# A change to a kernel

A Trainium2 kernel in raw Bass. Each change is traced through the code before it is run; then its result is given, and at the end why.

## The inputs

From the reference program:

~~~python
D_MODEL = 1024
BATCH = 1
SEQ = 512
DEPTH = 1
CHUNK = 64
Q_BLOCK = 128
SB_HEADS = 8
SB_HD = 64
SB_DIM = SB_HEADS * SB_HD
ML_HEADS = 4
ML_HD = 128
ML_DIM = ML_HEADS * ML_HD
CONV_W = 4
MEM_LEN = 256
MEM_HEADS = 4
MEM_HD = 128
MEM_DIM = MEM_HEADS * MEM_HD
N_BRANCH = 3
N_KEYS = 128
N_EXPERTS = N_KEYS * N_KEYS
PEER_HEADS = 8
PEER_QDIM = 256
PEER_HALF = PEER_QDIM // 2
PEER_TOPK = 16
PEER_BLOCK = 128
EPS = 1e-6
IN_COLS = 3 * SB_DIM + 3 * ML_DIM + 2 * ML_HEADS + ML_DIM + MEM_DIM + N_BRANCH * D_MODEL
kernel_name = "hybrid_stickbreak_mlstm_memxattn_peer"
_drawn_inputs = setup_inputs
def setup_inputs(seed: int = 0) -> dict:
    key = jax.random.key(seed)
    ks = jax.random.split(key, 26)
    def nrm(k, shape, scale):
        return jax.random.normal(k, shape, jnp.float32) * scale
    L = DEPTH
    return {
        "x": nrm(ks[0], (BATCH, SEQ, D_MODEL), 1.0),
        "mem": nrm(ks[1], (BATCH, MEM_LEN, D_MODEL), 1.0),
        "g_mix": 1.0 + nrm(ks[2], (L, D_MODEL), 0.1),
        "w_in": nrm(ks[3], (L, D_MODEL, IN_COLS), D_MODEL ** -0.5),
        "b_igate": nrm(ks[4], (L, ML_HEADS), 0.1),
        "b_fgate": 3.0 + nrm(ks[5], (L, ML_HEADS), 0.5),
        "conv_w": nrm(ks[6], (L, CONV_W, 2 * ML_DIM), 0.5),
        "conv_b": nrm(ks[7], (L, 2 * ML_DIM), 0.02),
        "ml_norm_g": 1.0 + nrm(ks[8], (L, ML_HD), 0.1),
        "mem_norm_g": 1.0 + nrm(ks[9], (L, D_MODEL), 0.1),
        "w_mem_kv": nrm(ks[10], (L, D_MODEL, 2 * MEM_DIM), D_MODEL ** -0.5),
        "q_norm_g": 1.0 + nrm(ks[11], (L, MEM_HD), 0.1),
        "k_norm_g": 1.0 + nrm(ks[12], (L, MEM_HD), 0.1),
        "w_sb_o": nrm(ks[13], (L, SB_DIM, D_MODEL), SB_DIM ** -0.5),
        "w_ml_o": nrm(ks[14], (L, ML_DIM, D_MODEL), ML_DIM ** -0.5),
        "w_mem_o": nrm(ks[15], (L, MEM_DIM, D_MODEL), MEM_DIM ** -0.5),
        "b_gate": nrm(ks[16], (L, N_BRANCH * D_MODEL), 0.1),
        "w_out": nrm(ks[17], (L, D_MODEL, D_MODEL), D_MODEL ** -0.5),
        "g_ffn": 1.0 + nrm(ks[18], (L, D_MODEL), 0.1),
        "w_peer_q": nrm(ks[19], (L, D_MODEL, PEER_HEADS * PEER_QDIM), D_MODEL ** -0.5),
        "peer_k1": nrm(ks[20], (L, PEER_HEADS, N_KEYS, PEER_HALF), PEER_HALF ** -0.5),
        "peer_k2": nrm(ks[21], (L, PEER_HEADS, N_KEYS, PEER_HALF), PEER_HALF ** -0.5),
        "peer_u": nrm(ks[22], (L, N_EXPERTS, D_MODEL), D_MODEL ** -0.5),
        "peer_v": nrm(ks[23], (L, N_EXPERTS, D_MODEL), 0.5),
    }
def setup_inputs(seed=0):
    import zlib
    import numpy as np
    out = dict(_drawn_inputs(seed))
    spreads = {}
    factors = {'b_igate': 64.0, 'conv_b': 3.348, 'q_norm_g': 3.16, 'k_norm_g': 3.259}
    for name, (base, spread) in spreads.items():
        noise = np.random.default_rng([zlib.crc32(name.encode()), seed]).standard_normal(out[name].shape)
        drawn = base * np.exp(spread * noise) if base else spread * noise
        out[name] = __import__('jax').numpy.asarray(drawn.astype(out[name].dtype))
    for name, factor in factors.items():
        out[name] = (out[name] * factor).astype(out[name].dtype)
    return out
~~~

## The kernel

This version passes the check below. Parts that the changes do not touch are left out, as marked.

~~~python
from contextlib import ExitStack
import concourse.bass as bass
import numpy as np
from concourse import mybir
F32 = mybir.dt.float32
F32R = mybir.dt.float32r
BF16 = mybir.dt.bfloat16
U32 = mybir.dt.uint32
ALU = mybir.AluOpType
ACT = mybir.ActivationFunctionType
AX = mybir.AxisListType
P = 128
T = 512
TT = T // P
D = 1024
KD = D // P
MEM = 256
MT = MEM // P
SBH, SBD = 8, 64
MLH = 4
NH = 4
HD = 128
BANK = 512
CAUSAL_AT = [0, 512, 1024, 896]
# ... lines 25 to 30 left out
NEG = -3.0e38
GT = 8
PAIR = 2
# ... lines 34 to 39 stand in the diff
N_GATE = N_TOP + PER_BLOCK * (NBLK // 4)
PAIRS = SBH // 2
MASKED = -1.0e30
EARLY = (N_GATE + 8, N_GATE + 12, N_GATE + 16)
SPREAD = 128.0
KEEP = 1.0 - 1.0 / SPREAD
I_T, I_IF, I_N, I_KV, I_G, I_BR, I_OUT, I_PQ = 0, 16, 17, 33, 41, 65, 77, 85
ITEMS = 101
# ... lines 48 to 54 stand in the diff
    if n in KV_AT:
        n = I_KV + KV_AT.index(n)
    elif I_KV <= n < I_G + GATES_IN_KV:
        n = I_G + (n - I_KV - 2) // 3
    return n + 1 if n > I_IF else n
EXP_AFTER, TURN_AFTER = (10, 20, 31, 44), (20, 33, 45, 52)
C_MIX, C_MEM, C_FFN, C_BGATE, C_CONVW, C_CONVB, C_MLG, C_QG, C_KG, NCOLS = 0, 8, 16, 24, 48, 80, 88, 89, 90, 91
def at_least(eng, sem, value):
    if isinstance(value, int) and value <= 0:
        return
    eng.wait_ge(sem, value)
def build(nc, A, out, gates_dram, pre_dram, acts_dram):
    ctx = ExitStack()
    with ctx:
        def sb(name, cols, dt=F32, rows=P):
            return ctx.enter_context(nc.sbuf_tensor(name, [rows, cols], dt))
        def sem(name):
            return ctx.enter_context(nc.semaphore(name))
        ident = sb("ident", P)
# ... lines 74 to 87 left out
        def carve(name, at, size, dt=F32):
            assert at + size <= STORE, (name, at + size)
            with ExitStack() as held:
                if at:
                    held.enter_context(nc.sbuf_tensor("before_" + name, [P, at], F32))
# ... lines 93 to 127 left out
        pre_stage = carve("pre_stage", 5120, 1024)
# ... lines 129 to 166 left out
        xr4 = parts(xT_r, KD, T)
# ... lines 168 to 170 left out
        h3 = h_res.rearrange("p (t d) -> p t d", d=D)
        hs3 = h_scaled.rearrange("p (t d) -> p t d", d=D)
        xa3 = x_again.rearrange("p (t d) -> p t d", d=D)
        raw3 = w_raw.rearrange("p (s c) -> p s c", c=D)
        wr4 = w_r.rearrange("p (s w c) -> p s w c", s=2, w=2)
# ... lines 176 to 200 left out
        r_abs, r_f, r_lf, r_b, r_a, r_max, r_m, r_zero = (row(n) for n in range(8))
        r_all3 = r_all.rearrange("p (h t) -> p h t", t=T)
        S_X, S_Q, S_K, S_ML, S_H = 0, 6, 22, 30, 46
# ... lines 204 to 224 left out
        v2 = [v.rearrange("p (w c) -> p w c", w=2) for v in v_pairs]
        w2 = w_pairs.rearrange("p (s w t) -> p s w t", s=4, w=2)
# ... lines 227 to 233 left out
        iota3 = iota_exp.bitcast(BF16).rearrange("p (k t) -> p k t", t=PAIR)
        ps = ctx.enter_context(nc.psum_tensor("ps", [P, 8 * BANK], F32))
        def bank(b, n=1):
# ... lines 237 to 242 stand in the diff
        squared, rooted, scaled = sem("squared"), sem("rooted"), sem("scaled")
        turned, xT_hi, xT_out, memT_hi, memT_out = (
            sem("turned"), sem("xT_hi"), sem("xT_out"), sem("memT_hi"), sem("memT_out"))
# ... lines 246 to 252 stand in the diff
        pre_stored = [sem(f"pre_stored{s}") for s in range(2)]
        pre_back = [sem(f"pre_back{s}") for s in range(4)]
        y_hi, y_lo, m_hi, m_lo = sem("y_hi"), sem("y_lo"), sem("m_hi"), sem("m_lo")
# ... lines 256 to 284 left out
        x2_made = sem("x2_made")
        u_hi, u_done, gelu_done = sem("u_hi"), sem("u_done"), sem("gelu_done")
        u_lo, u_lo_dve = sem("u_lo"), sem("u_lo_dve")
# ... lines 288 to 294 stand in the diff
                eng.wait_ge(w_lo_dve, made_by_dve + 1)
            elif not isinstance(n, int) or n >= 0:
                eng.wait_ge(w_lo_ready, n + (1 - made_by_dve))
        def wait_low_u(eng, n):
            if isinstance(n, int) and n < N_TOP:
                at_least(eng, u_lo, n + 1)
            else:
                eng.wait_ge(u_lo_dve, n - (N_TOP - 1))
        block = ctx.enter_context(nc.Block())
        @block.gpsimd
        def _(pool):
            pool.memset(ident[:, :], 0.0).then_inc(const_set, 1)
# ... lines 307 to 320 left out
            def keep_causal(buf, done):
# ... lines 322 to 324 left out
                                             fill=0.0, base=0, pattern=[[1, P]], channel_multiplier=-1)
                ins.then_inc(done, 1)
            def low_ws(base, count):
# ... lines 328 to 334 stand in the diff
                    with pool.Fori(0, count // 4) as o:
# ... lines 336 to 342 stand in the diff
            for h in range(MLH):
                pool.wait_ge(e_ready, h + 1)
                keep_causal(ew[h], e_masked)
            low_ws(I_G + 18, I_PQ + 1 - I_G - 18)
            pool.wait_ge(h_normed, 2 * TT)
            low_ws(I_PQ + 1, ITEMS - I_PQ - 1)
            pool.wait_ge(w_lo_ready, ITEMS - len(DVE_LOW))
            pool.iota(iota3, pattern=[[1, NKEYS], [0, PAIR]], base=0, channel_multiplier=0,
                      allow_small_or_imprecise_dtypes=True).then_inc(const_made, 1)
            for n in range(N_TOP):
                pool.wait_ge(u_hi, n + 1)
                pool.tensor_tensor(u2[n % 4][:, 1, :], u_raw[n % 4], u2[n % 4][:, 0, :].bitcast(F32),
                                   ALU.subtract).then_inc(u_lo, 1)
        @block.sync
# ... lines 357 to 363 stand in the diff
            load_item(0, 0)
            sp.dma_start(cols[:, :], A["cols"]).then_inc(params_in, 16)
            sp.dma_start(bif[:, :], A["bif"]).then_inc(params_in, 16)
            for s in range(1, 4):
                load_item(s, s)
# ... lines 369 to 375 stand in the diff
                load_item(I_IF + s, s)
            with sp.Fori((I_IF + 4) // 4, (I_KV - 1) // 4) as i:
                for s in range(4):
                    load_item(i * 4 + s, s, 1)
            sp.wait_ge(rows_made, 1)
            sp.dma_start(acts_dram[0, 0:4, :], r_max).then_inc(max_out, 16)
            loaded = I_KV - 1
            for m in range(24):
# ... lines 384 to 390 left out
                sp.wait_ge(pre_out, m + 1)
                sp.dma_start(pre_dram[m // 2, :, (m % 2) * T:(m % 2 + 1) * T],
                             pre_stage[:, (m % 2) * T:(m % 2 + 1) * T]).then_inc(pre_stored[m % 2], 16)
# ... lines 394 to 431 left out
            sp.wait_ge(item_done, I_OUT)
            for n in range(2):
                load_u(n, n)
            sp.wait_ge(hT_done, KD)
# ... lines 436 to 483 left out
            with sp.Fori(1, NCH // 2 - 1) as j:
                for s in range(2):
                    load_four(j * 2 + s, s)
                    load_g(j * 2 + (s + 2), s)
            load_four(NCH - 2, 0)
# ... lines 489 to 506 stand in the diff
                        pe.wait_ge(landed, k + 1)
                    for ww, wa in PARTS:
                        ins = pe.matmul(bank(b), wr4[:, s, ww, k * P:(k + 1) * P], act[:, wa, k, :],
                                        start=k == 0 and ww + wa == 0, stop=k == KD - 1 and ww == 1)
                ins.then_inc(item_done, 1)
            def n_item(n, s, j, b0, act, tiles, landed=None):
                take_item(n)
                for k in range(2):
                    if landed is not None:
                        pe.wait_ge(landed, (2 * j + k) // 2 + 1)
                    for t in range(tiles):
                        for ww, wa in PARTS:
                            ins = pe.matmul(bank(b0 + t), act[:, wa, 2 * j + k, t * P:(t + 1) * P],
                                            wr4[:, s, ww, k * BANK:(k + 1) * BANK],
                                            start=j == 0 and k == 0 and ww + wa == 0,
                                            stop=j == 3 and k == 1 and ww == 1, skip_group_check=True)
# ... lines 523 to 528 stand in the diff
                    ins = turn(bank(k)[:, i * P:(i + 1) * P], xs3[:, i, k * P:(k + 1) * P])
                    if i == TT - 1:
                        ins.then_inc(turned, 1)
            for n in range(4):
                t_item(n, n % 2, n, xr4, landed=xT_out if n == 0 else None)
            pe.wait_ge(scaled, TT + MT)
            for k in range(KD):
                for i in range(MT):
                    ins = turn(bank(4 + k // 2)[:, (k % 2 * MT + i) * P:(k % 2 * MT + i + 1) * P],
                               mems3[:, i, k * P:(k + 1) * P])
                ins.then_inc(turned, 1)
            with pe.Fori(1, I_IF // 4) as i:
                for s in range(4):
# ... lines 542 to 548 stand in the diff
                elif b == 1:
                    pe.wait_ge(proj_out, I_IF)
                    pe.wait_ge(rows_made, 1)
                elif b >= 2:
                    pe.wait_ge(n_out, (b - 1) * TT)
                for j in range(4):
                    n = I_N + 4 * b + j
# ... lines 556 to 564 stand in the diff
                for j in range(4):
                    n = KV_AT[4 * b + j]
                    n_item(n, n % 2, j, (4, 2)[b], mr4, MT)
# ... lines 568 to 572 left out
            def turn_rows():
                pe.wait_ge(thr_made, 1)
                pe.wait_ge(y_out, PAIRS - 1)
                for i, r in enumerate((r_a, r_m)):
                    for t in range(TT):
                        at = (i * TT + t) * 4
                        ins = turn(bank(6)[:, at:at + 4], r[:, t * P:(t + 1) * P], 4)
                ins.then_inc(cols_turned, 1)
            def causal(s, kt, q0=None):
                q0 = kt if q0 is None else q0
                at = s * 3 * BANK + CAUSAL_AT[kt] + (q0 - kt) * P
# ... lines 584 to 589 left out
            def sb_scores(p):
# ... lines 591 to 595 left out
                for h in range(2):
                    for kt in range(TT):
                        ins = pe.matmul(causal(h, kt)[:, 0:P], ident_bf, mask_bf, start=False, stop=False,
                                        skip_group_check=True)
                ins.then_inc(z_ready, 1)
            def sb_suffix(h):
                for w, made in enumerate((keep_hi, keep_lo)):
                    pe.wait_ge(made, h + 1)
                    for kt in range(TT):
                        upto = TT if h < 2 else min(kt + 2, TT)
                        for k2 in range(kt, upto):
                            behind = rest_r if h >= 2 and kt else ones_r
                            ins = pe.matmul(causal(h % 2, kt, k2), tri_r if k2 == kt else behind,
                                            part(lkr[w][h % 2], k2), start=False, stop=w == 1 and k2 == upto - 1,
                                            skip_group_check=True)
# ... lines 611 to 641 left out
            def ml_values(h):
                pe.wait_ge(w_ready, h + 1)
                for t in range(TT):
                    at = (h % 2 * 3 + t // 2) * BANK + (t % 2) * (HD + 1)
# ... lines 646 to 657 left out
            pe.wait_ge(num_out, MLH)
# ... lines 659 to 669 left out
            def mem_scores(h):
                at_least(pe, mexp_ready, h - 1)
                for t in range(TT):
                    at = (h % 2) * 2 * BANK + t * MEM
# ... lines 674 to 706 left out
            def branch(b):
                pe.wait_ge(y_lo, b + 1)
                for i in range(4):
# ... lines 710 to 715 left out
                    for e in range(2):
                        for k in range(4):
                            for ww, wa in PARTS:
                                at = (wa * 4 + k) * T
# ... lines 720 to 722 left out
                    ins.then_inc(item_done, 1)
# ... lines 724 to 733 left out
            for t in range(TT):
# ... lines 735 to 739 left out
                ins.then_inc(item_done if t == TT - 1 else out_tile, 1)
# ... lines 741 to 802 left out
            pe.wait_ge(x2_made, KD)
# ... lines 804 to 807 left out
            def gate_group(g, s):
                pe.wait_ge(oh_ready, g + 1)
                at_least(pe, gate_out, g - 1)
                for q in range(GT):
                    for w in range(2):
                        at = (2 + 4 * (s % 2)) * BANK + q * P
# ... lines 814 to 817 left out
            def gate_blocks(j):
                for i in range(0, 16, 2):
                    gate_group(j * 16 + i, i % 4)
                    gate_group(j * 16 + i + 1, i % 4 + 1)
                    at, end = 12 * i, 12 * i + 24
                    while at < end:
# ... lines 824 to 826 left out
                        at = upto
# ... lines 828 to 839 left out
            def landed(s):
                pe.wait_ge(v_lo, NKEYS - CH + 1 + s)
                pe.wait_ge(w_lo, NKEYS - CH + 1 + s)
            landed(0)
            for q in range(TT):
                down(0, q)
            for q in range(TT - 1):
                for s in range(1, CH):
                    if q == 0:
# ... lines 849 to 860 stand in the diff
            steps = [0]
            def link(ins):
                steps[0] += 1
                ins.then_inc(act_step, 1)
                act.wait_ge(act_step, steps[0])
# ... lines 866 to 871 left out
            for dst, src in ((tri_r, neg_tri[:, :]), (ones_r, neg_ones[:, :]), (ident_bf, ident[:, :]), (mask_bf, mask)):
                act.activation(dst, src, ACT.Copy).then_inc(sb_consts, 1)
# ... lines 874 to 891 left out
                               scale=1.0 / D).then_inc(rooted, 1)
            def high_w(n, q):
                act.wait_ge(w_in[q], (n // 4 + 1) * 16 if isinstance(n, int) else n * 4 + (16 - 4 * q))
# ... lines 895 to 901 stand in the diff
                act.activation(xr4[:, 0, k, :], bank(k), ACT.Copy,
                               scale=cols[:, C_MIX + k:C_MIX + k + 1]).then_inc(xT_hi, 1)
            for n in range(4):
                act.wait_ge(item_done, n + 1)
                act.activation(projT3[:, n, :], bank(n), ACT.Copy, scale=SBD ** -0.5).then_inc(proj_out, 1)
                high_w(n + 2, (n + 2) % 4)
                if n == 0:
                    mem_norm()
            def project(i, last=False):
                for s in range(4):
                    act.wait_ge(item_done, i * 4 + (s + 1))
                    act.activation(projT[:, bass.ds((i * 4 + s) * T, T)], bank(s), ACT.Copy).then_inc(proj_out, 1)
                    if last and s == 2:
                        act.wait_ge(if_in, 16)
                        act.wait_ge(w_in[I_IF % 4], (I_IF // 4 + 1) * 16)
                        link(act.activation(raw3[:, I_IF % 4, :].rearrange("p (k c) -> p k c", c=P)[:, :, 32:32 + MLH],
                                            wf_raw.rearrange("p (k c) -> p k c", c=MLH), ACT.Copy))
                    high_w(i * 4 + (s + 2), (s + 2) % 4)
            with act.Fori(1, I_IF // 4 - 1) as i:
                project(i)
# ... lines 922 to 929 stand in the diff
            for b in range(4):
                for j in range(4):
                    n = I_N + 4 * b + j + 2
                    high_w(n, n % 4)
# ... lines 934 to 959 left out
            def hi_part(h):
                act.wait_ge(*((keep_ready, h + 1) if h < 2 else (keep_summed, h - 1)))
                act.activation(lkr[0][h % 2], lk[h % 2], ACT.Copy).then_inc(keep_hi, 1)
# ... lines 963 to 989 left out
            for h in range(NH):
                act.wait_ge(qkT_done, h + 1)
                act.activation(mem_qT3[:, h, :], bank(h), ACT.Copy, scale=qg_scaled[:, 0:1]).then_inc(qkT_out, 1)
            act.wait_ge(qkT_done, NH + 1)
            act.activation(mem_kT, bank(4, 2), ACT.Copy, scale=cols[:, C_KG:C_KG + 1]).then_inc(qkT_out, 1)
            act.wait_ge(y_out, PAIRS)
            act.activation(y_r[:, 0:2048], y_sbT, ACT.Copy).then_inc(y_hi, 1)
            high_ws(I_G + 23)
            def mem_exp(h):
                act.wait_ge(mmax_ready, h + 1)
                at_least(act, mpT_done, h - 1)
                for t in range(TT):
                    at = (h % 2) * 2 * BANK + t * MEM
# ... lines 1003 to 1009 left out
            for h in range(NH):
                act.wait_ge(mpT_done, h + 1)
                at_least(act, my_done, h - 1)
                act.activation(probsT[:, h % 2, :, :], bank(4, 2).rearrange("p (m t) -> p m t", t=T),
                               ACT.Copy).then_inc(mpT_out, 1)
# ... lines 1015 to 1018 left out
            for h in range(MLH):
                act.wait_ge(mlT_done, h + 1)
                act.activation(yT[1][:, h, :], bank(h), ACT.Copy, scale=cols[:, C_MLG:C_MLG + 1]).then_inc(mlT_out, 1)
            act.wait_ge(mlT_out, MLH)
            act.activation(y_r[:, 4096:6144], y_mlT, ACT.Copy).then_inc(y_hi, 1)
            act.wait_ge(my_out, NH)
            act.wait_ge(y_lo, 2)
            act.activation(y_r[:, 8192:10240], y_memT, ACT.Copy).then_inc(y_hi, 1)
# ... lines 1027 to 1029 left out
            def merged_hi(q):
                act.wait_ge(gated, 10 + 2 * q)
                act.activation(merged_r[:, q * D:(q + 1) * D], mergedT[:, q * D:(q + 1) * D], ACT.Copy).then_inc(m_hi, 1)
# ... lines 1033 to 1041 left out
            def square_h(b, t):
                c_ = S_H + 4 * (1 - b) + t
# ... lines 1044 to 1054 left out
            for t in range(TT):
                c_ = slice(S_H + t, S_H + t + 1)
# ... lines 1057 to 1060 left out
            for k in range(KD):
                act.wait_ge(hT_done, k + 1)
                g_ = cols[:, C_FFN + k:C_FFN + k + 1]
                act.activation(hr4[:, 0, k, :], bank(k), ACT.Copy, scale=g_).then_inc(hT_hi, 1)
            def score_copy(g, s):
                act.wait_ge(score_done, g + 1)
                at_least(act, score_used, g - 1)
                act.activation(sc3[:, s % 2, :], bank(4 + s % 2), ACT.Copy).then_inc(score_out, 1)
            def high_u(n, s):
                act.wait_ge(u_in[s], (n - s) * 4 + 16 if isinstance(n, int) else n * 4 + (16 - 4 * s))
                at_least(act, u_done, n - 3)
                act.activation(u2[s][:, 0, :], u_raw[s], ACT.Copy, scale=KEEP).then_inc(u_hi, 1)
            def queries(i, last=False):
                for s in range(4):
                    act.wait_ge(item_done, i * 4 + (I_PQ + s + 1))
                    at_least(act, score_done, i * 4 + (s - 3))
                    act.activation(qryT3[:, s, :], bank(s), ACT.Copy).then_inc(pq_out, 1)
# ... lines 1078 to 1092 left out
            act.wait_ge(item_done, ITEMS)
# ... lines 1094 to 1104 left out
            def gate_copy(g, i):
                act.wait_ge(gate_done, g + 1)
                act.activation(stage4[:, i // 4 % 2, :, (i % 4) * GT:(i % 4 + 1) * GT],
                               bank(2 + 4 * (i % 2), 2).rearrange("p (q k) -> p k q", k=NKEYS),
                               ACT.Copy).then_inc(gate_out, 1)
# ... lines 1110 to 1124 left out
            def prepare(n, s):
                act.wait_ge(v_in[s], (n - s) * 4 + 16 if isinstance(n, int) else n * 4 + (16 - 4 * s))
                at_least(act, down_done, n - 3)
                act.activation(v2[s][:, 0, :], vr[:, s, :], ACT.Copy, scale=KEEP).then_inc(v_hi, 1)
                act.wait_ge(w_full, n + 1)
                act.activation(w2[:, s, 0, :], wf[:, s % 2, :], ACT.Copy, scale=1.0 / SPREAD).then_inc(w_hi, 1)
# ... lines 1131 to 1143 left out
        def _(dve):
            steps = [0]
            def link(ins):
                steps[0] += 1
                ins.then_inc(dve_step, 1)
                dve.wait_ge(dve_step, steps[0])
            dve.wait_ge(const_made, 4)
            dve.tensor_tensor(rest_r, neg_ones[:, :], neg_tri[:, :], ALU.subtract).then_inc(rest_made, 1)
# ... lines 1152 to 1161 stand in the diff
                dve.wait_ge(xT_hi, k + 1)
                dve.scalar_tensor_tensor(out=xr4[:, 1, k, :], in0=bank(k), scalar=cols[:, C_MIX + k:C_MIX + k + 1],
                                         in1=xr4[:, 0, k, :].bitcast(F32), op0=ALU.mult,
                                         op1=ALU.subtract).then_inc(xT_out, 1)
            dve.wait_ge(rooted, TT + 1)
            link(dve.reciprocal(rstd[:, TT:S_Q], roots[:, TT:S_Q]))
            for i in range(MT):
                dve.tensor_scalar(mems3[:, i, :], mems3[:, i, :], rstd[:, TT + i:TT + i + 1], None,
                                  ALU.mult).then_inc(scaled, 1)
            for k in range(KD):
                g_ = cols[:, C_MEM + k:C_MEM + k + 1]
                dve.wait_ge(turned, KD + k // 2 * 2 + 2)
                src = bank(4 + k // 2)[:, k % 2 * MEM:(k % 2 + 1) * MEM]
                dve.tensor_scalar(mr4[:, 0, k, :], src, g_, None, ALU.mult).then_inc(memT_hi, 1)
                dve.wait_ge(memT_hi, k + 1)
                dve.scalar_tensor_tensor(out=mr4[:, 1, k, :], in0=src, scalar=g_,
                                         in1=mr4[:, 0, k, :].bitcast(F32), op0=ALU.mult,
                                         op1=ALU.subtract).then_inc(memT_out, 1)
            def conv(g):
                dve.wait_ge(proj_out, 8 + g + 1)
                at_least(dve, silu_done, g - 1)
                x_, y_ = projT3[:, 8 + g, :], conv_out[:, g % 2, :]
                w = [cols[:, C_CONVW + g * 4 + k:C_CONVW + g * 4 + k + 1] for k in range(4)]
                link(dve.tensor_scalar(y_, x_, w[3], cols[:, C_CONVB + g:C_CONVB + g + 1], ALU.mult, ALU.add))
                for k in range(3):
                    lag = 3 - k
                    ins = dve.scalar_tensor_tensor(out=y_[:, lag:T], in0=x_[:, 0:T - lag], scalar=w[k],
                                                   in1=y_[:, lag:T], op0=ALU.mult, op1=ALU.add)
# ... lines 1190 to 1195 stand in the diff
            link(dve.tensor_tensor(r_lf, r_f, r_abs, ALU.subtract))
# ... lines 1197 to 1208 stand in the diff
                conv(2 * b + 1)
                dve.wait_ge(item_done, I_N + 4 * b + 4)
                for t in range(TT):
# ... lines 1212 to 1217 left out
                    if b == 3 and t == 1:
                        low_w(I_KV + 1)
            low_w(I_KV + 2)
            dve.wait_ge(n_out, 4 * TT)
            link(dve.tensor_tensor(qk_squares[:, 0:2048], mem_q, mem_q, ALU.mult))
            dve.tensor_reduce(sums[:, S_Q:S_K], qk_squares[:, 0:2048].rearrange("p (g c) -> p g c", c=HD), AX.X,
                              ALU.add).then_inc(qk_squared, 1)
# ... lines 1225 to 1231 stand in the diff
                dst = mem_k3 if t < MT else mem_v3
                dve.tensor_copy(dst[:, t % MT, :], bank((4, 2)[t // MT] + t % MT)).then_inc(n_out, 1)
            take_gate(0)
            low_w(I_KV + 4)
            low_w(I_KV + 5)
# ... lines 1237 to 1240 left out
            dve.tensor_reduce(sums[:, S_K:S_ML], qk_squares[:, 2048:3072].rearrange("p (g c) -> p g c", c=HD), AX.X,
                              ALU.add).then_inc(qk_squared, 1)
# ... lines 1243 to 1257 left out
            dve.tensor_tensor(k_, k_, spread(rstd[:, S_K:S_ML], 8, HD), ALU.mult).then_inc(qk_normed, 1)
# ... lines 1259 to 1261 left out
            def keep(h):
                dve.wait_ge(ln_ready, h + 1)
                dve.scalar_tensor_tensor(out=lk[h % 2], in0=region(h % 2), scalar=0.0, in1=lk[h % 2],
                                         op0=ALU.max, op1=ALU.add).then_inc(keep_ready, 1)
# ... lines 1266 to 1268 left out
                for k in (2, 1):
                    at = CAUSAL_AT[k] + P
# ... lines 1271 to 1275 left out
            def low_part(h):
                dve.wait_ge(keep_hi, h + 1)
                dve.tensor_tensor(lkr[1][h % 2], lk[h % 2], lkr[0][h % 2].bitcast(F32), ALU.subtract).then_inc(keep_lo, 1)
# ... lines 1279 to 1311 left out
            def weigh(h):
                dve.wait_ge(e_masked, h + 1)
                dve.wait_ge(s_ready, h + 1)
                dve.scalar_tensor_tensor(out=ew[h], in0=region(h % 2), scalar=HD_SCALE, in1=ew[h],
                                         op0=ALU.mult, op1=ALU.mult).then_inc(w_ready, 1)
            def divide(h):
# ... lines 1318 to 1325 left out
                for t in range(TT):
                    at = (h % 2 * 3 + t // 2) * BANK + (t % 2) * (HD + 1)
# ... lines 1328 to 1337 left out
            dve.wait_ge(num_out, MLH)
            link(dve.tensor_tensor(squares, y_ml, y_ml, ALU.mult))
            dve.tensor_reduce(sums[:, S_ML:S_H], squares.rearrange("p (g c) -> p g c", c=HD), AX.X,
                              ALU.add).then_inc(ml_squared, 1)
# ... lines 1342 to 1347 left out
            dve.tensor_tensor(y_ml, y_ml, ml_o, ALU.mult).then_inc(ml_normed, 1)
# ... lines 1349 to 1354 left out
            def mem_share(h):
# ... lines 1356 to 1359 left out
                dve.tensor_tensor(p_, p_, spread(den[:, 16 + n4:20 + n4], 4, MEM), ALU.mult).then_inc(mp_ready, 1)
# ... lines 1361 to 1407 left out
            def add_x(b, t):
                c_ = slice(b * BANK, (b + 1) * BANK)
                dve.tensor_tensor(h3[:, t, c_], bank(4 * b + t), xa3[:, t, c_], ALU.add).then_inc(h_out, 1)
            def norm_h(t):
                c_ = slice(S_H + t, S_H + t + 1)
# ... lines 1413 to 1443 left out
            def top16(vals, idx, width, src, src2):
                n = len(vals)
                def at(x, g):
# ... lines 1447 to 1479 left out
            def winners(t):
                L = lists[t % 2]
                b_ = best_v.rearrange("p (h r) -> p h r", r=TOPK)
                dve.tensor_tensor(L.gate.rearrange("p (h r) -> p h r", r=TOPK), b_,
                                  b_[:, :, 0:1].broadcast_to([P, PH, TOPK]), ALU.subtract).then_inc(cand_top, 1)
# ... lines 1485 to 1492 left out
            def finish_lists(t):
# ... lines 1494 to 1505 left out
                dve.tensor_tensor(L.out[:, 2, :].rearrange("p (h r) -> p h r", r=TOPK), e_, spread(g_rec, PH, TOPK),
                                  ALU.mult).then_inc(list_ready, 1)
            def take_lists(t):
                c_ = slice(t * P, (t + 1) * P)
# ... lines 1510 to 1512 left out
                dve.tensor_tensor(e_bf[:, 3, c_], bank(2)[:, 2 * P:3 * P], e_bf[:, 2, c_],
                                  ALU.subtract).then_inc(list_out, 1)
# ... lines 1515 to 1528 left out
            def one_hots(g, i):
# ... lines 1530 to 1541 left out
                dve.tensor_tensor(ohb[:, 3 * s + 2], ohb[:, 12], rows_of(3), ALU.mult).then_inc(oh_ready, 1)
            def low_u(n, s):
                dve.wait_ge(u_hi, n + 1)
                dve.tensor_tensor(u2[s][:, 1, :], u_raw[s], u2[s][:, 0, :].bitcast(F32),
                                  ALU.subtract).then_inc(u_lo_dve, 1)
# ... lines 1547 to 1565 left out
            def prepare_four(c, par, first=0, last=CH):
                for s in range(first, last):
# ... lines 1568 to 1572 left out
                    dve.tensor_tensor(wf[:, s % 2, :].rearrange("p (b t) -> p b t", t=BLK),
                                      ai3[:, s, :].rearrange("p (b t) -> p b t", t=BLK), g4[:, par, :, s, :],
                                      ALU.mult).then_inc(w_full, 1)
                    dve.wait_ge(v_hi, n + 1)
                    dve.tensor_tensor(v2[s][:, 1, :], vr[:, s, :], v2[s][:, 0, :].bitcast(F32),
                                      ALU.subtract).then_inc(v_lo, 1)
                    dve.wait_ge(w_hi, n + 1)
                    dve.scalar_tensor_tensor(out=w2[:, s, 1, :], in0=w2[:, s, 0, :].bitcast(F32),
                                             scalar=-KEEP * SPREAD, in1=wf[:, s % 2, :], op0=ALU.mult,
                                             op1=ALU.add).then_inc(w_lo, 1)
# ... lines 1583 to 1590 left out
            with dve.Fori(1, NCH // 2) as j:
                for i in range(2):
                    prepare_four(j * 2 + i, i)
            for q in range(TT - 1):
# ... lines 1595 to 1605 stand in the diff
    def cols(v):
        return v.reshape(-1, P).T
    def t_blocks(w):
        k, g = w.shape[0] // P, w.shape[1] // P
        return w.reshape(k, P, g, P).transpose(2, 1, 0, 3)
    def n_blocks(w):
        k, b = w.shape[0] // P, w.shape[1] // BANK
# ... lines 1613 to 1652 left out
~~~

## The check

Each version is built for the chip and then run in the instruction-level simulator with its race detector on. The run must end, and the outputs must be finite and agree with the reference within bounds. A version can fail by a data race, a semaphore race, a deadlock, NaN or inf, wrong values, a read of memory that it has not written, or a refusal by the build. The simulator fills memory that was never written with NaN and refuses most reads of bytes that still belong to an earlier tile.

## Change 1, to the kernel above

~~~diff
--- before.py
+++ after.py
@@ -34,6 +34,8 @@
 BLK = 32
 NBLK = T // BLK
 CH = 4
+WARM_TURNS = 32
+LAST_CUTS = ((0, 512), (512, 768), (768, 1024))
 NCH = NKEYS // CH
 RING, N_PRE = 0, NKEYS
 N_TOP, PER_BLOCK = 56, 12
@@ -48,7 +50,10 @@
 PARTS = ((0, 0), (0, 1), (1, 0))
 KV_AT = (33, 34, 36, 37, 39, 40, 42, 43)
 GATES_IN_KV = 4
-DVE_LOW = tuple(I_KV + d for d in (1, 2, 4, 5, 7, 8, 10, 11))
+GATE_ASIDE = 5
+def gate_bank(m):
+    return 6 if m == GATE_ASIDE else 7
+DVE_LOW = (0,) + tuple(I_KV + d for d in (1, 2, 4, 5, 7, 8, 10, 11))
 def gate_at(m):
     return I_KV + 2 + 3 * m if m < GATES_IN_KV else I_G + m
 def weights_of(n):
@@ -237,6 +242,7 @@
             return ps[:, b * BANK:(b + n) * BANK]
         const_set, const_made = sem("const_set"), sem("const_made")
         max_out, max_in, if_in, f_row = sem("max_out"), sem("max_in"), sem("if_in"), sem("f_row")
+        if_low, f_sum = sem("if_low"), sem("f_sum")
         params_in, keys_in, xa_in = sem("params_in"), sem("keys_in"), sem("xa_in")
         x_in = [sem(f"x_in{i}") for i in range(TT)]
         mem_in = sem("mem_in")
@@ -246,7 +252,7 @@
         act_step, dve_step, pool_step = sem("act_step"), sem("dve_step"), sem("pool_step")
         w_in = [sem(f"w_in{s}") for s in range(4)]
         w_hi_ready, w_lo_ready, item_done = sem("w_hi_ready"), sem("w_lo_ready"), sem("item_done")
-        w_lo_dve = sem("w_lo_dve")
+        w_lo_dve, w_one_hi = sem("w_lo_dve"), sem("w_one_hi")
         h_half, h_biased = sem("h_half"), sem("h_biased")
         proj_out, n_out, pq_out, h_out, out_tile = sem("proj_out"), sem("n_out"), sem("pq_out"), sem("h_out"), sem("out_tile")
         pre_out, sig_done, br_used, gated = sem("pre_out"), sem("sig_done"), sem("br_used"), sem("gated")
@@ -288,7 +294,7 @@
         v_hi, v_lo, w_full, w_hi, w_lo = sem("v_hi"), sem("v_lo"), sem("w_full"), sem("w_hi"), sem("w_lo")
         down_done, tile_done, flushed, stored = sem("down_done"), sem("tile_done"), sem("flushed"), sem("stored")
         CONSTS = 6
-        def wait_low_w(eng, n, made_by_dve=0):
+        def wait_low_w(eng, n, made_by_dve=1):
             if isinstance(n, int):
                 made_by_dve = sum(d < n for d in DVE_LOW)
             if isinstance(n, int) and n in DVE_LOW:
@@ -328,7 +334,7 @@
                 def four(o, m):
                     for q in range(m):
                         n = base + q
-                        pool.wait_ge(w_hi_ready, o * 4 + (n + 1))
+                        pool.wait_ge(w_hi_ready, o * 4 + n)
                         pool.tensor_tensor(wr4[:, n % 2, 1, :], raw3[:, n % 4, :], wr4[:, n % 2, 0, :].bitcast(F32),
                                            ALU.subtract).then_inc(w_lo_ready, 1)
                 if count >= 4:
@@ -336,7 +342,20 @@
                         four(o, 4)
                 if count % 4:
                     four(count // 4, count % 4)
-            low_ws(0, I_KV + 1)
+            pool.wait_ge(w_in[1], 16)
+            pool.wait_ge(w_lo_dve, 1)
+            pool.tensor_copy(wr4[:, 1, 0, :], raw3[:, 1, :]).then_inc(w_one_hi, 1)
+            pool.wait_ge(w_one_hi, 1)
+            pool.tensor_tensor(wr4[:, 1, 1, :], raw3[:, 1, :], wr4[:, 1, 0, :].bitcast(F32),
+                               ALU.subtract).then_inc(w_lo_ready, 1)
+            low_ws(2, I_IF - 2)
+            pool.wait_ge(w_hi_ready, I_IF)
+            raw_k = raw3[:, I_IF % 4, :].rearrange("p (k c) -> p k c", c=P)
+            hi_k = wr4[:, I_IF % 2, 0, :].rearrange("p (k c) -> p k c", c=P)
+            for i, done in ((0, if_low), (32, w_lo_ready)):
+                pool.tensor_tensor(hi_k[:, :, 64 + i:64 + i + MLH], raw_k[:, :, i:i + MLH],
+                                   hi_k[:, :, i:i + MLH].bitcast(F32), ALU.subtract).then_inc(done, 1)
+            low_ws(I_IF + 1, I_KV - I_IF)
             for n in (I_KV + 3, I_KV + 6, I_KV + 9):
                 low_ws(n, 1)
             low_ws(I_KV + 12, I_G + 6 - I_KV)
@@ -357,7 +376,7 @@
         def _(sp):
             for i in range(TT):
                 sp.dma_start(xs3[:, i, :], A["x"][i * P:(i + 1) * P, :]).then_inc(x_in[i], 16)
-            def load_item(n, s, skip=0, made_by_dve=0):
+            def load_item(n, s, skip=0, made_by_dve=1):
                 wait_low_w(sp, n - 4, made_by_dve)
                 w = weights_of(n) if isinstance(n, int) else n + skip
                 sp.dma_start(raw3[:, s, :], A["w"][w]).then_inc(w_in[s], 16)
@@ -369,7 +388,9 @@
             sp.dma_start(mems3, A["mem"].rearrange("(t p) d -> p t d", p=P)).then_inc(mem_in, 16)
             sp.dma_start(wf_raw.rearrange("p (k c) -> p k c", c=MLH),
                          A["w"][I_IF + 1].rearrange("p (k c) -> p k c", c=P)[:, :, 0:MLH]).then_inc(if_in, 16)
-            with sp.Fori(1, I_IF // 4) as i:
+            for n in range(4, 8):
+                load_item(n, n % 4)
+            with sp.Fori(2, I_IF // 4) as i:
                 for s in range(4):
                     load_item(i * 4 + s, s)
             for s in range(4):
@@ -489,18 +510,17 @@
             for t in range(TT - 1):
                 sp.wait_ge(flushed, t + 1)
                 sp.dma_start(out[t * P:(t + 1) * P, :], h3[:, t, :]).then_inc(stored, 16)
-            for h in range(2):
-                c_ = slice(h * BANK, (h + 1) * BANK)
-                sp.wait_ge(flushed, TT + h)
-                sp.dma_start(out[(TT - 1) * P:TT * P, c_], h3[:, TT - 1, c_]).then_inc(stored, 16)
-            sp.wait_ge(stored, 16 * (TT + 1))
+            for i, (c0, c1) in enumerate(LAST_CUTS):
+                sp.wait_ge(flushed, TT + i)
+                sp.dma_start(out[(TT - 1) * P:TT * P, c0:c1], h3[:, TT - 1, c0:c1]).then_inc(stored, 16)
+            sp.wait_ge(stored, 16 * (TT - 1 + len(LAST_CUTS)))
         @block.tensor
         def _(pe):
             def turn(dst, src, rows_=P):
                 return pe.transpose(dst, src, ident[0:rows_, 0:rows_])
-            def take_item(n, made_by_dve=0):
+            def take_item(n, made_by_dve=1):
                 wait_low_w(pe, n, made_by_dve)
-            def t_item(n, s, b, act, landed=None, made_by_dve=0):
+            def t_item(n, s, b, act, landed=None, made_by_dve=1):
                 take_item(n, made_by_dve)
                 for k in range(KD):
                     if landed is not None:
@@ -523,6 +543,8 @@
                 ins.then_inc(item_done, 1)
             pe.wait_ge(const_set, CONSTS)
             pe.wait_ge(const_made, 4)
+            for i in range(WARM_TURNS):
+                turn(bank(7)[:, 0:P], ident[:, :])
             for i in range(TT):
                 pe.wait_ge(scaled, i + 1)
                 for k in range(KD):
@@ -542,7 +564,13 @@
                     pe.wait_ge(proj_out, i * 4 + (s - 3))
                     t_item(i * 4 + s, s % 2, s, xr4)
             pe.wait_ge(proj_out, I_IF - 3)
-            t_item(I_IF, 0, 0, xr4)
+            take_item(I_IF)
+            pe.wait_ge(if_low, 1)
+            for k in range(KD):
+                for wa in range(2):
+                    ins = pe.matmul(bank(0), wr4[:, I_IF % 2, 0, k * P:(k + 1) * P], xr4[:, wa, k, :],
+                                    start=k == 0 and wa == 0, stop=k == KD - 1 and wa == 1)
+            ins.then_inc(item_done, 1)
             for b in range(4):
                 if b == 0:
                     pe.wait_ge(memT_out, KD)
@@ -556,9 +584,9 @@
                     n_item(n, n % 2, j, 4 * (1 - b % 2), xr4, TT)
             pe.wait_ge(n_out, 3 * TT)
             def gate_item(m):
-                at_least(pe, pre_out, m)
+                at_least(pe, pre_out, m - (m == GATE_ASIDE))
                 n = gate_at(m)
-                t_item(n, n % 2, 7, xr4)
+                t_item(n, n % 2, gate_bank(m), xr4)
             for b in range(2):
                 if b == 1:
                     pe.wait_ge(n_out, 4 * TT)
@@ -849,12 +877,12 @@
                         landed(s)
                     ins = down(s, q, stop=s == CH - 1)
                 ins.then_inc(tile_done, 1)
-            for h in range(2):
+            for c0, c1 in LAST_CUTS:
                 for s in range(1, CH):
                     for w in range(2):
-                        ins = pe.matmul(bank(2 * q + 2 + h), w2[:, s, w, (q + 1) * P:(q + 2) * P],
-                                        v2[s][:, w, h * BANK:(h + 1) * BANK],
-                                        start=False, stop=s == CH - 1 and w == 1, skip_group_check=True)
+                        ins = pe.matmul(ps[:, 6 * BANK + c0:6 * BANK + c1], w2[:, s, w, (TT - 1) * P:TT * P],
+                                        v2[s][:, w, c0:c1], start=False, stop=s == CH - 1 and w == 1,
+                                        skip_group_check=True)
                 ins.then_inc(tile_done, 1)
         @block.scalar
         def _(act):
@@ -895,7 +923,6 @@
                 at_least(act, item_done, n - 1)
                 act.activation(wr4[:, q % 2, 0, :], raw3[:, q, :], ACT.Copy).then_inc(w_hi_ready, 1)
             high_w(0, 0)
-            high_w(1, 1)
             act.wait_ge(params_in, 32)
             for k in range(KD):
                 act.wait_ge(turned, k + 1)
@@ -922,8 +949,9 @@
             project(I_IF // 4 - 1, last=True)
             high_w(I_N + 1, (I_N + 1) % 4)
             act.wait_ge(item_done, I_N)
-            act.activation(r_zero, bank(0)[32:32 + MLH, :], ACT.Copy).then_inc(f_row, 1)
-            act.wait_ge(f_row, 1)
+            for dst, at in ((r_zero, 32), (r_f, 96), (r_max, 64)):
+                act.activation(dst, bank(0)[at:at + MLH, :], ACT.Copy).then_inc(f_row, 1)
+            act.wait_ge(f_sum, 1)
             link(act.activation(r_abs, r_zero, ACT.Abs, bias=bif[:, 1:2]))
             link(act.activation(r_abs, r_abs, ACT.Exp, scale=-1.0))
             act.activation(r_abs, r_abs, ACT.Ln, bias=1.0).then_inc(if_ln, 1)
@@ -1152,10 +1180,15 @@
             dve.wait_ge(x_in[1], 16)
             dve.scalar_tensor_tensor(out=work[:, D:2 * D], in0=xs3[:, 1, :], scalar=1.0, in1=xs3[:, 1, :], op0=ALU.mult,
                                      op1=ALU.mult, accum_out=sums[:, 1:2]).then_inc(squared, 1)
+            def low_w(n):
+                dve.wait_ge(w_hi_ready, max(n, 1))
+                dve.tensor_tensor(wr4[:, n % 2, 1, :], raw3[:, n % 4, :], wr4[:, n % 2, 0, :].bitcast(F32),
+                                  ALU.subtract).then_inc(w_lo_dve, 1)
             for i in range(TT):
                 dve.wait_ge(rooted, i + 1)
                 link(dve.reciprocal(rstd[:, i:i + 1], roots[:, i:i + 1]))
                 dve.tensor_scalar(xs3[:, i, :], xs3[:, i, :], rstd[:, i:i + 1], None, ALU.mult).then_inc(scaled, 1)
+            low_w(0)
             dve.wait_ge(params_in, 32)
             dve.tensor_scalar(qg_scaled[:, :], cols[:, C_QG:C_QG + 1], HD_SCALE, None, ALU.mult).then_inc(q_scaled, 1)
             for k in range(KD):
@@ -1190,6 +1223,8 @@
                     if k < 2:
                         link(ins)
                 ins.then_inc(conv_done, 1)
+            dve.wait_ge(f_row, 3)
+            dve.tensor_tensor(r_zero, r_zero, r_f, ALU.add).then_inc(f_sum, 1)
             dve.wait_ge(if_ln, 1)
             link(dve.tensor_scalar(r_f, r_zero, bif[:, 1:2], 0.0, ALU.add, ALU.min))
             dve.memset(r_zero, 0.0)
@@ -1197,12 +1232,9 @@
             link(dve.tensor_tensor_scan(r_b, r_lf, r_zero, 0.0, ALU.add, ALU.add))
             link(dve.scalar_tensor_tensor(out=r_a, in0=bank(0)[0:4, :], scalar=bif[:, 0:1], in1=r_b,
                                           op0=ALU.add, op1=ALU.subtract))
+            link(dve.tensor_tensor(r_a, r_a, r_max, ALU.add))
             link(dve.tensor_tensor_scan(r_max, r_a, r_a, 0.0, ALU.max, ALU.max))
             dve.tensor_tensor(r_m, r_b, r_max, ALU.add).then_inc(rows_made, 1)
-            def low_w(n):
-                dve.wait_ge(w_hi_ready, n + 1)
-                dve.tensor_tensor(wr4[:, n % 2, 1, :], raw3[:, n % 4, :], wr4[:, n % 2, 0, :].bitcast(F32),
-                                  ALU.subtract).then_inc(w_lo_dve, 1)
             natural = [sb_v3, None, ml_o3, mem_q3]
             for b in range(4):
                 conv(2 * b)
@@ -1225,7 +1257,7 @@
             def take_gate(m):
                 dve.wait_ge(item_done, gate_at(m) + 1)
                 at_least(dve, pre_stored[m % 2], m // 2 * 16)
-                dve.tensor_scalar(pre_stage[:, (m % 2) * T:(m % 2 + 1) * T], bank(7),
+                dve.tensor_scalar(pre_stage[:, (m % 2) * T:(m % 2 + 1) * T], bank(gate_bank(m)),
                                   cols[:, C_BGATE + m:C_BGATE + m + 1], None, ALU.add).then_inc(pre_out, 1)
             def take_kv(t):
                 dve.wait_ge(item_done, KV_AT[4 * (t // MT) + 3] + 1)
@@ -1595,11 +1627,11 @@
                 dve.wait_ge(tile_done, q + 1)
                 dve.scalar_tensor_tensor(out=h3[:, q, :], in0=bank(2 * q, 2), scalar=SPREAD, in1=h3[:, q, :],
                                          op0=ALU.mult, op1=ALU.add).then_inc(flushed, 1)
-            for h in range(2):
-                c_ = slice(h * BANK, (h + 1) * BANK)
-                dve.wait_ge(tile_done, TT + h)
-                dve.scalar_tensor_tensor(out=h3[:, TT - 1, c_], in0=bank(2 * TT - 2 + h), scalar=SPREAD,
-                                         in1=h3[:, TT - 1, c_], op0=ALU.mult, op1=ALU.add).then_inc(flushed, 1)
+            for i, (c0, c1) in enumerate(LAST_CUTS):
+                dve.wait_ge(tile_done, TT + i)
+                dve.scalar_tensor_tensor(out=h3[:, TT - 1, c0:c1], in0=ps[:, 6 * BANK + c0:6 * BANK + c1],
+                                         scalar=SPREAD, in1=h3[:, TT - 1, c0:c1], op0=ALU.mult,
+                                         op1=ALU.add).then_inc(flushed, 1)
 def layouts(I):
     def f(n):
         return np.asarray(I[n])
~~~

### Trace

1. The diff, in order.
- Constants `WARM_TURNS`, `LAST_CUTS`, `GATE_ASIDE`, `gate_bank`; `DVE_LOW` gains item 0.
- New semaphores `if_low`, `f_sum`, `w_one_hi`; default `made_by_dve` goes 0 to 1.
- Pool: the `w_hi_ready` threshold drops by one; item 1's high part moves to Pool; item 16 puts its low parts in columns 64 and 96 of `wr4`'s high half.
- SP: items 4 to 7 are unrolled; the last output tile goes out in three pieces.
- PE: 32 transposes into bank 7; item 16 uses only the high tile; gate 5 goes to bank 6; the last tile has three column ranges of banks 6 and 7.
- ACT: `high_w(1, 1)` goes; three row copies on `f_row`.
- DVE: `low_w(0)` moves early, `f_sum` and an add into `r_a` are new, gate 5 reads bank 6, and there are three last flushes.

2. Do the high counts still name the right item? ACT makes item 0 (count 1), then items 2, 3 and on, so item n gives count n. Pool's `o * 4 + n` asks 2 for item 2. `low_ws(2, 14)` runs `Fori(0, 3)` for items 2 to 13, then `four(3, 2)` waits 14 and 15, with slots 2 and 3 correct for 14 and 15. `low_ws(17, 17)` covers 17 to 33 and ends on count 33. DVE's `max(n, 1)` gives 1 for item 0 and 34 for item 34. All agree.

3. Do the low counts agree? Pool gives 1 at item 1, 15 at item 15 and 16 at item 16. `wait_low_w` for integer 1 waits `w_lo_ready` 1. Integer 0 waits `w_lo_dve` 1, and item 34 waits `w_lo_dve` 2. A loop value n waits n. A rolled load of item 4 would wait 0, but the unrolled form passes integer 0 and waits `w_lo_dve` 1. The loop from i=2 first waits 4 for item 8. Later, `ITEMS - len(DVE_LOW)` is 101 - 9 = 92, Pool's total. Explicit `made_by_dve` arguments in left-out calls cannot be checked.

4. Who writes item 1's high half before it is read? Pool waits `w_in[1]` 16, copies, waits its own `w_one_hi` 1, then subtracts. PE waits `w_lo_ready` 1. ACT next overwrites that buffer for item 3 behind `item_done` 2, which follows PE's use. Closed by those waits.

5. Could the early wait form a cycle? DVE's `low_w(0)` needs ACT's `high_w(0, 0)`, which needs the load of item 0 and nothing from DVE beyond the x norms that precede it in DVE's order. Pool's item 1 needs `low_w(0)`. PE's item 0 needs `xT_out`, which follows on DVE. No cycle appears.

6. Item 16. ACT writes f-gate columns into `raw3[:, 0]` and links, then `high_w(16, 0)` raises `w_hi_ready` to 16. Pool waits 16, reads columns 0:4 and 32:36 and writes 64:68 and 96:100, all disjoint. PE waits `w_lo_ready` 16 and `if_low` 1. Sixteen matmuls cover both activation parts, `start` once and `stop` once. Rows 64 and 96 of bank 0 therefore hold the low gate products. Both operands on Pool are SBUF, which is legal.

7. Gate rows. ACT copies rows 32, 96 and 64 to `r_zero`, `r_f`, `r_max`; `f_row` reaches 3. DVE waits 3, adds `r_f` into `r_zero`, and raises `f_sum`; ACT waits 1 before `Abs`. DVE rewrites `r_f` only after `if_ln`. `r_max` is added into the linked `r_a` and only then overwritten by the scan, behind another link. Bank 0 is next written after `rows_made`. Values and order hold.

8. Warm transposes write bank 7 before anybody reads it. `turn(bank(k))` at k=7 is on PE as well; matmuls complete in program order, so the real data lands last. `ident` is covered by `const_made`.

9. Gate 5. `gate_item(5)` waits `pre_out` 4 and uses bank 6; gate 6 waits 6, so bank 7's gate 4 is evacuated. `take_gate(5)` reads bank 6 too. Bank 6 was last used by the b=2 n-items, drained by `n_out` 3·TT. The calls to gate 5 and the next use of bank 6 in the stick-breaking part are left out, so nothing is settled from those lines.

10. The last tile. PE runs `for c0, c1 in LAST_CUTS`, six matmuls each. Range (0, 512) is bank 6. Range (512, 768) is the first half of bank 7: float32 columns 3584 to 3839. Range (768, 1024) is columns 3840 to 4095, also bank 7. Increments take `tile_done` to 4, 5, 6; DVE waits `TT + i` = 4, 5, 6, so the counts agree. SP waits `flushed` 4, 5, 6 and `stored` 16·6 = 96, from three whole tiles and three pieces.

11. Can DVE read bank 7 while PE writes it? At `tile_done` 5, DVE starts `in0=ps[:, 6 * BANK + c0:6 * BANK + c1]` with c0=512: bank 7, all 128 partitions. PE has meanwhile gone straight on to six 256-column matmuls at c0=768: bank 7, all 128 partitions. No PE wait on `flushed` stands between cuts 1 and 2. The bytes are disjoint, but the Trainium skill's PSUM page says a TensorE write and a VectorE read on one bank and quadrant collide even at disjoint columns, and that guarding must go by bank.

12. Might DVE still be busy with cut 0 and so arrive late? That is timing, not an order: DVE flushes 512 columns while PE runs cut 1, and nothing makes it end after cut 2. Cut 0 itself is safe, since PE then writes bank 7 while DVE reads bank 6. The old code split at the bank edge and had no such pair. The surrounding code also guards by bank: the memory transposes wait `turned` for `KD + k // 2 * 2 + 2`, that is, until both halves of a bank are finished. Cut 1 against cut 2 lacks that guard.

13. Weighing: the renumbering, item 16 and the gate rows close. Gate 5 stays open only in unseen lines. The second flush of the last tile against PE's third cut is an unordered pair in one PSUM bank on every run, reached near the end. The expected failure is a PSUM bank conflict reported as a race.

Verdict before the run: it fails with a data race (chance of passing: 22 in 100).

### Result

The version failed with a data race.

~~~text
PsumBankConflict: PSUM bank conflict (core 0): DVE READ(ps) and the earlier PE WRITE(ps) both use PSUM bank 7, partitions 0-31, and nothing orders them: the earlier instruction is PE instruction #8014 and engine DVE is only synchronized with PE instructions through #8008.
Prior Instruction I-7195 :  PE Matmult out=[dt.float32@ps_set+3840:[[4096, 128], [1, 256]]] in=[dt.float32r@v_r3_set+1792:[[2048, 128], [1, 256]], dt.float32r@w_pairs_set+3968:[[4096, 128], [1, 128]]] start_tensor_calc=False stop_tensor_calc=True tile_size=(128, 128) tile_position=(0, 0)  update:S[tile_done]++1
Current Instruction I-11296 : DVE TensorScalarPtr wait:S[tile_done]>=5 out=[dt.float32@h_res_set+3584:[[4096, 128], [1, 256]]] in=[dt.float32@ps_set+3584:[[4096, 128], [1, 256]], 128, dt.float32@h_res_set+3584:[[4096, 128], [1, 256]]] op0=AluOpType.mult reverse0=False op1=AluOpType.add reverse1=False apply_transpose=False is_tensor_scalar_addr=False is_scalar_tensor_tensor=True is_tensor_tensor_scan=False negate_second_output=False  update:S[flushed]++1
~~~

## Trying a fix

Step 11 found it: DVE's read at `ps_set+3584` waits `tile_done` 5, PE #8008, while cut 2's write at `ps_set+3840`, ending at #8014, shares bank 7. That flush must wait for count 6; doing so keeps all three cuts and adds no PE stall.

~~~diff
--- before.py
+++ after.py
@@ -1629,5 +1629,5 @@
                                          op0=ALU.mult, op1=ALU.add).then_inc(flushed, 1)
             for i, (c0, c1) in enumerate(LAST_CUTS):
-                dve.wait_ge(tile_done, TT + i)
+                dve.wait_ge(tile_done, TT + (0, 2, 2)[i])
                 dve.scalar_tensor_tensor(out=h3[:, TT - 1, c0:c1], in0=ps[:, 6 * BANK + c0:6 * BANK + c1],
                                          scalar=SPREAD, in1=h3[:, TT - 1, c0:c1], op0=ALU.mult,
~~~

DVE now waits 4, 6, 6, so bank 6 is read after cut 0 and bank 7 only after both of its cuts. `tile_done` still ends at 6, and PE waits for no flush, so no cycle arises. `flushed` and `stored` keep their counts and the three pieces still leave separately. The remaining risk is wrong values from the new item 16 or low parts, which only the final comparison would show; that seems small. Chance of passing: 91 in 100.

The patched version passed the check.

The run confirms that moving the second flush's wait from `tile_done` 5 to 6 clears the bank 7 report, and the outputs agree; the patched version was not run on a chip. It cures the fault. It gives up the overlap of that flush with cut 2's matmuls, while the three pieces, their flushes and their stores remain. A PE wait for `flushed` `TT + 1`, the count that cut 1's flush raises, before cut 2 would be another place to mend.

## Why change 1 failed

The rule that decides the case is in the Trainium skill's PSUM page: two engines on one bank and quadrant need an order, even at disjoint columns. Before the change each final flush read a whole bank, and its `tile_done` count came after PE's last write there.

A chip is exposed too: by the skill page, overlapping accesses raise `PSUM_COLLISION`, end with status 1004 and mostly give the reader wrong data. Whether they overlap in time here was not run.

The trace in hindsight. The forecast was right, and step 11 decided it. Step 10's ranges and counts recount correctly.

Step 12 is false where it says "the memory transposes wait `turned`": PE makes those transposes and raises `turned`; it is DVE that waits `KD + k // 2 * 2 + 2` before reading. The point about guarding by bank stands.

Step 9 left gate 5 open on left-out lines. The patched version keeps that move to bank 6 and passes, so the doubt is settled for the simulator. Steps 3 and 5 also leaned on left-out lines, the explicit `made_by_dve` calls and ACT's start; the patched version keeps both. The trace named no firm second fault, and the run showed none.

To carry over. When an evacuation is cut into finer column ranges so that it overlaps later matmuls, divide each range by 512 float32 columns and check that no range being read shares a PSUM bank and quadrant with one still being written without a wait between them.
